# A change to a kernel

A Trainium2 kernel in Tile. Each change is traced through the code before it is run; then its result is given, and at the end why.

## The reference

~~~python
import numpy as np
def setup_inputs():
    batch, m, k, n = 16, 512, 512, 512
    return {
        "a": np.random.randn(batch, k, m).astype(np.float32),
        "b": np.random.randn(batch, n, k).astype(np.float32),
    }
def reference(a: np.ndarray, b: np.ndarray) -> np.ndarray:
    return np.matmul(a.transpose(0, 2, 1), b.transpose(0, 2, 1)).astype(np.float32)
import numpy as _np_drawn
_drawn = setup_inputs
def setup_inputs():
    _np_drawn.random.seed(27415084)
    return _drawn()
~~~

## The kernel

This version passes the check below.

~~~python
from contextlib import ExitStack
import concourse.bass as bass
import concourse.tile as tile
from concourse import bass_utils, mybir
from concourse.masks import make_identity
from concourse._compat import with_exitstack
@with_exitstack
def kernel_body(
    ctx: ExitStack,
    tc: tile.TileContext,
    a: bass.AP,
    b: bass.AP,
    out: bass.AP,
):
    nc = tc.nc
    P = 128
    B, K, M = a.shape
    _, N, _ = b.shape
    KO = K // P
    KJ = KO // 2
    MO = M // P
    NR = 2 * N // P
    assert B % 2 == 0 and B > 8
    f32 = mybir.dt.float32
    cdt = mybir.dt.bfloat16
    a_v = a.rearrange("b (ki ko) m -> b ki ko m", ko=KO)
    b_v = b.rearrange("(p g) (ni r) k -> p (g ni) r k", g=2, r=NR)
    out_v = out.rearrange("b (mi mo) n -> b mi mo n", mo=MO)
    LOADS = 4
    PAIRS = 3
    OUTS = 5
    LAG = 3
    TAIL = 3
    H = B // 2
    STORED = H - (H - OUTS) + 1
    stored = tc.alloc_semaphore("stored")
    all_stored = nc.sync.alloc_register("all_stored")
    with tc.tile_critical():
        sb = lambda name, shape, dt: ctx.enter_context(nc.sbuf_tensor(name, shape, dt))
        ps = lambda name, shape, dt: ctx.enter_context(nc.psum_tensor(name, shape, dt))
        sem = tc.alloc_semaphore
        a_sb = [sb(f"a_sb{s}", [P, KO, M], f32) for s in range(LOADS)]
        b_sb = [sb(f"b_sb{s}", [P, NR, K], f32) for s in range(PAIRS)]
        o_sb = [sb(f"o_sb{s}", [P, 2, MO, N], f32) for s in range(OUTS)]
        a_bf = [sb(f"a_bf{s}", [P, KO, M], cdt) for s in range(2)]
        b_bf = sb("b_bf", [P, NR, K], cdt)
        bt_sb = [sb(f"bt_sb{s}", [P, KJ, N], f32) for s in range(2)]
        identity = sb("identity", [P, P], f32)
        bt_ps = ps("bt_ps", [P, KJ, NR, P], f32)
        o_ps = [ps(f"o_ps{s}", [P, MO // 2, N], f32) for s in range(2)]
        a_in = [sem(f"a_in{s}") for s in range(LOADS)]
        b_in = [sem(f"b_in{s}") for s in range(PAIRS)]
        o_out = [sem(f"o_out{s}") for s in range(OUTS)]
        turned = sem("turned")
        summed = sem("summed")
        last_go = sem("last_go")
        id_go = sem("id_go")
        bc_go = sem("bc_go")
        bt_go = sem("bt_go")
        ac_go = sem("ac_go")
        od_go = sem("od_go")
        oa_go = sem("oa_go")
        def store(eng, j, part=slice(0, 2)):
            eng.dma_start(
                out_v[2 * j + part.start:2 * j + part.stop].rearrange("b p mo n -> p b mo n"),
                o_sb[j % OUTS][:, part],
            ).then_inc(o_out[j % OUTS] if j + OUTS < H else stored, 16)
        def run_sp(sp):
            for i in range(B):
                for p in ([0] if i == 0 else [(i + 1) // 2] if i % 2 and i + 1 < B else []):
                    if p >= PAIRS:
                        sp.wait_ge(turned, p - PAIRS + 1)
                    sp.dma_start(b_sb[p % PAIRS][:], b_v[p]).then_inc(b_in[p % PAIRS], 16)
                s, use = i % LOADS, i // LOADS
                if use:
                    sp.wait_ge(summed, MO * (i - LOADS) + 1)
                if i % 2 == 0 and i // 2 >= OUTS:
                    sp.wait_ge(o_out[i // 2 % OUTS], 16 * (i // 2 // OUTS))
                sp.dma_start(a_sb[s][:], a_v[i]).then_inc(a_in[s], 16)
            for j in range(H - TAIL, H - 1):
                sp.wait_ge(summed, MO * (2 * j + 2) + 3)
                store(sp, j)
            sp.wait_ge(summed, MO * (B - 1) + 3)
            store(sp, H - 1, slice(0, 1))
            sp.wait_ge(last_go, 3)
            store(sp, H - 1, slice(1, 2))
            sp.reg_mov(all_stored, 16 * STORED)
        def run_pool(pool):
            pool.sem_inc(od_go, 1)
            pool.sem_inc(oa_go, 1)
            pool.memset(identity[:], 0.0).then_inc(id_go, 1)
            pool.wait_ge(id_go, 1)
            pool.affine_select(
                out=identity[:],
                in_=identity[:],
                compare_op=mybir.AluOpType.not_equal,
                fill=1.0,
                base=0,
                pattern=[[-1, P]],
                channel_multiplier=1,
            ).then_inc(id_go, 1)
        def cast_a(act, i):
            s = i % LOADS
            act.wait_ge(a_in[s], 16 * (i // LOADS + 1))
            act.copy(a_bf[i % 2][:], a_sb[s][:]).then_inc(ac_go, 1)
        def copy_out(eng, i, rm, go):
            q = rm if isinstance(rm, int) else rm.stop - 1
            eng.wait_ge(summed, MO * i + q + 1)
            copy = eng.copy if eng is nc.scalar else eng.tensor_copy
            h = q // 2
            p = rm - 2 * h if isinstance(rm, int) else slice(None)
            copy(o_sb[i // 2 % OUTS][:, i % 2, rm, :], o_ps[h][:, p, :]).then_inc(go, 1)
        def run_dve(dve):
            def cast_b(p, h):
                n = 3 if h and p + 1 == H else 1
                r = slice(h * NR // 2, (h + 1) * NR // 2)
                dve.wait_ge(b_in[p % PAIRS], 16 * (p // PAIRS + 1))
                dve.tensor_copy(b_bf[:, r, :], b_sb[p % PAIRS][:, r, :]).then_inc(bc_go, n)
            def turn(p, g):
                if g == 0:
                    dve.wait_ge(turned, p + 1)
                dve.tensor_copy(
                    bt_sb[g][:].rearrange("p j (ni r) -> p j ni r", r=NR),
                    bt_ps[:].rearrange("p j r (g ni) -> p g j ni r", g=2)[:, g],
                ).then_inc(bt_go, 1)
            cast_b(0, 0)
            cast_b(0, 1)
            turn(0, 0)
            for p in range(H):
                if p + 1 < H:
                    cast_b(p + 1, 0)
                copy_out(dve, 2 * p, slice(0, 2), od_go)
                turn(p, 1)
                if p + 1 < H:
                    cast_b(p + 1, 1)
                    copy_out(dve, 2 * p + 1, slice(0, 2), od_go)
                    turn(p + 1, 0)
            copy_out(dve, B - 1, slice(0, 2), last_go)
        def run_act(act):
            cast_a(act, 0)
            for i in range(B - 1):
                cast_a(act, i + 1)
                copy_out(act, i, slice(2, 4), oa_go)
                j, odd = divmod(i - LAG, 2)
                if odd and 0 <= j < H - TAIL:
                    store(act, j)
            copy_out(act, B - 1, 2, last_go)
            copy_out(act, B - 1, 3, last_go)
        def run_pe(pe):
            def take(s, n=1):
                pe.wait_ge(s, n).then_inc(s, -n)
            def turn(h):
                take(bc_go)
                w = b_bf[:].bitcast(f32).rearrange("p r (pk j) -> p r j pk", j=KJ)
                for j in range(KJ):
                    for r in range(h * NR // 2, (h + 1) * NR // 2):
                        last = pe.transpose(bt_ps[:, j, r, :], w[:, r, j, :], identity[:])
                if h:
                    last.then_inc(turned, 1)
            def half(x, h):
                a_r = a_bf[x][:].rearrange("p rk (pm rm) -> p rk rm pm", rm=MO)
                bt_h = bt_sb[x][:].bitcast(cdt).rearrange("p j (n h) -> p j h n", h=2)
                if h == 0:
                    if x == 0:
                        take(bt_go)
                    take(ac_go)
                take((od_go, oa_go)[h])
                for q in range(2):
                    for rk in range(KO):
                        last = pe.matmul(
                            o_ps[h][:, q, :],
                            a_r[:, rk, 2 * h + q, :],
                            bt_h[:, rk // 2, rk % 2, :],
                            start=(rk == 0),
                            stop=(rk == KO - 1),
                        )
                    last.then_inc(summed, 1)
            pe.wait_ge(id_go, 2)
            turn(0)
            turn(1)
            with pe.Fori(0, H) as _i:
                half(0, 0)
                half(0, 1)
                take(bt_go)
                turn(0)
                half(1, 0)
                turn(1)
                half(1, 1)
        run_sp(nc.sync)
        run_pool(nc.gpsimd)
        run_dve(nc.vector)
        run_act(nc.scalar)
        run_pe(nc.tensor)
    nc.sync.wait_ge(stored, nc.sync.snap(all_stored))
_INS = ['a', 'b']
_OUTS = [((16, 512, 512), 'float32')]
def kernel(**inputs):
    import numpy as _np
    import concourse.bacc as _bacc
    import concourse.tile as _tile
    from concourse import mybir as _mybir
    from concourse.bass_utils import run_bass_kernel_spmd as _run
    nc = _bacc.Bacc("TRN2", target_bir_lowering=False, num_devices=1)
    arrays, args = {}, []
    for name in _INS:
        a = _np.ascontiguousarray(inputs[name])
        if a.dtype.kind in "iu":
            a = a.astype(_np.int64)
        arrays[f"in_{name}_dram"] = a
        args.append(nc.dram_tensor(f"in_{name}_dram", a.shape, _mybir.dt.from_np(a.dtype), kind="ExternalInput").ap())
    for i, (shape, dtype) in enumerate(_OUTS):
        dt = _mybir.dt.from_np(_np.dtype(dtype))
        args.append(nc.dram_tensor(f"out_{i}_dram", shape, dt, kind="ExternalOutput").ap())
    with _tile.TileContext(nc) as tc:
        kernel_body(tc, *args)
    r = _run(nc, [arrays], core_ids=[0])
    got = tuple(r.results[0][f"out_{i}_dram"] for i in range(len(_OUTS)))
    return got[0]
~~~

## The check

Each version is built for the chip and then run in the instruction-level simulator with its race detector on. The run must end, and the outputs must be finite and agree with the reference within bounds. A version can fail by a data race, a semaphore race, a deadlock, NaN or inf, wrong values, a read of memory that it has not written, or a refusal by the build. The simulator fills memory that was never written with NaN and refuses most reads of bytes that still belong to an earlier tile. Tile gives a tile its slot at its first write; tiles of one tag take their slots in the order in which the code first writes them, while other ready work may be reordered; a deadlock over slots is found when the kernel is built.

## Change 1, to the kernel above

~~~diff
--- before.py
+++ after.py
@@ -32,7 +32,7 @@
     LAG = 3
     TAIL = 3
     H = B // 2
-    STORED = H - (H - OUTS) + 1
+    STORED = H - (H - OUTS) + 2
     stored = tc.alloc_semaphore("stored")
     all_stored = nc.sync.alloc_register("all_stored")
     with tc.tile_critical():
@@ -54,23 +54,27 @@
         turned = sem("turned")
         summed = sem("summed")
         last_go = sem("last_go")
+        end_go = sem("end_go")
         id_go = sem("id_go")
         bc_go = sem("bc_go")
         bt_go = sem("bt_go")
         ac_go = sem("ac_go")
         od_go = sem("od_go")
         oa_go = sem("oa_go")
-        def store(eng, j, part=slice(0, 2)):
+        def store(eng, j, part=slice(0, 2), mo=slice(0, MO)):
             eng.dma_start(
-                out_v[2 * j + part.start:2 * j + part.stop].rearrange("b p mo n -> p b mo n"),
-                o_sb[j % OUTS][:, part],
+                out_v[2 * j + part.start:2 * j + part.stop, :, mo].rearrange("b p mo n -> p b mo n"),
+                o_sb[j % OUTS][:, part, mo],
             ).then_inc(o_out[j % OUTS] if j + OUTS < H else stored, 16)
         def run_sp(sp):
             for i in range(B):
                 for p in ([0] if i == 0 else [(i + 1) // 2] if i % 2 and i + 1 < B else []):
                     if p >= PAIRS:
                         sp.wait_ge(turned, p - PAIRS + 1)
-                    sp.dma_start(b_sb[p % PAIRS][:], b_v[p]).then_inc(b_in[p % PAIRS], 16)
+                    for r in (slice(0, 1), slice(1, NR)) if p == 0 else (slice(0, NR),):
+                        sp.dma_start(
+                            b_sb[p % PAIRS][:, r, :], b_v[p][:, r, :]
+                        ).then_inc(b_in[p % PAIRS], 16)
                 s, use = i % LOADS, i // LOADS
                 if use:
                     sp.wait_ge(summed, MO * (i - LOADS) + 1)
@@ -82,8 +86,10 @@
                 store(sp, j)
             sp.wait_ge(summed, MO * (B - 1) + 3)
             store(sp, H - 1, slice(0, 1))
-            sp.wait_ge(last_go, 3)
-            store(sp, H - 1, slice(1, 2))
+            sp.wait_ge(last_go, 2)
+            store(sp, H - 1, slice(1, 2), slice(0, MO - 1))
+            sp.wait_ge(end_go, 1)
+            store(sp, H - 1, slice(1, 2), slice(MO - 1, MO))
             sp.reg_mov(all_stored, 16 * STORED)
         def run_pool(pool):
             pool.sem_inc(od_go, 1)
@@ -114,7 +120,7 @@
             def cast_b(p, h):
                 n = 3 if h and p + 1 == H else 1
                 r = slice(h * NR // 2, (h + 1) * NR // 2)
-                dve.wait_ge(b_in[p % PAIRS], 16 * (p // PAIRS + 1))
+                dve.wait_ge(b_in[p % PAIRS], 16 * (p // PAIRS + (2 if p % PAIRS == 0 else 1)))
                 dve.tensor_copy(b_bf[:, r, :], b_sb[p % PAIRS][:, r, :]).then_inc(bc_go, n)
             def turn(p, g):
                 if g == 0:
@@ -145,7 +151,7 @@
                 if odd and 0 <= j < H - TAIL:
                     store(act, j)
             copy_out(act, B - 1, 2, last_go)
-            copy_out(act, B - 1, 3, last_go)
+            copy_out(act, B - 1, 3, end_go)
         def run_pe(pe):
             def take(s, n=1):
                 pe.wait_ge(s, n).then_inc(s, -n)
~~~

### Trace

1. The diff, in order:
   - `STORED` goes from `H - (H - OUTS) + 1` to `+ 2`. It feeds the final wait on `stored`.
   - A new semaphore `end_go`.
   - `store` gains `mo`, which slices dim 2 of `out_v` and of `o_sb`.
   - The load of `b_v[0]` becomes two DMAs (r 0:1 and 1:8), both on `b_in[0]`.
   - The last image's store is split: `last_go` is waited to 2, then mo 0:3 is stored; `end_go` is waited to 1, then mo 3:4.
   - `cast_b` waits `16 * (p // PAIRS + 2)` when `p % PAIRS == 0`.
   - ScalarE's final copy increments `end_go` instead of `last_go`.

2. Constants: B=16, H=8, KO=4, KJ=2, MO=4, NR=8, PAIRS=3, OUTS=5, TAIL=3.

3. `STORED`. Does the count match the stores that increment `stored`? The choice is `o_out[j % OUTS] if j + OUTS < H else stored`, so j=0,1,2 use `o_out` and j=3..7 use `stored`. ScalarE issues j<5, so j=3 and j=4 there; that needs i=2j+4, at most 12, inside `range(B - 1)`. SP issues j=5 and j=6 whole, and j=7 in three parts: image 14, image 15 mo 0:3, image 15 mo 3:4. The total is 2+2+3 = 7. The formula gives 8-3+2 = 7, a wait for 112. The wait is for the full sum, so no intermediate value can satisfy it.

4. `store` defaults. With `mo=slice(0, 4)` the expression `out_v[..., :, mo]` names the same elements as before. With slice(0,3) both sides are [128,1,3,512]; with slice(3,4) both are [128,1,1,512]. `out_v` is `b mi mo n` with row mi*4+mo, and `o_sb` is indexed [p, image, mo, n], so mo has the same meaning on both sides. The last dim is contiguous and partitions come from dim 0 of `o_sb`. Parts 0:3 and 3:4 are disjoint in DRAM, so two stores in flight write no common byte.

5. The b load. `b_v` is `p (g ni) r k` with ni=64, so `b_v[0]` is [128,8,512]. The pieces `[:, 0:1, :]` and `[:, 1:8, :]` match `b_sb[0]` slices of 1 and 7 rows; together they cover r=0..7 exactly once. Runs are at least 2 KiB. Only p=0 takes the split branch; the other pairs issue one DMA over 0:8.

6. Can `cast_b` pass before both pieces land? The Trainium skill's page on DMA bandwidth and descriptors warns that two DMAs in flight on one semaphore let an intermediate value mix their completions. Values on `b_in[0]`:
   - p=0: two DMAs, sum 32; the wait is 16*(0+2)=32, the full sum, so both have landed.
   - p=3: adds 16, sum 48; the wait is 16*(1+2)=48.
   - p=6: adds 16, sum 64; the wait is 16*(2+2)=64.
   Other slots: p=1,4,7 wait 16,32,48 on `b_in[1]`, which receives 16 each; p=2,5 wait 16,32. All agree.

7. Could p=3's increment help satisfy the wait for 32? SP issues p=3 after `sp.wait_ge(turned, 1)`. `turned` rises at the end of `turn(1)` on TensorE, after two `take(bc_go)`, so after `cast_b(0, 0)` and `cast_b(0, 1)` have both passed their waits and completed. The reload therefore follows both reads of `b_sb[0]` and both waits. At p=6 the wait is turned>=4, which follows the casts of p=3 in the same way.

8. The end. What increments `last_go`? `copy_out(dve, B - 1, slice(0, 2), last_go)` once and `copy_out(act, B - 1, 2, last_go)` once: sum 2. SP's wait for 2 needs both. The DVE copy writes `o_sb[2][:, 1, 0:2, :]`, ScalarE's writes `[:, 1, 2, :]`; the store reads `[:, 1:2, 0:3]`. Every byte read is covered.

9. `end_go`: one increment, by `copy_out(act, B - 1, 3, end_go)`. There q=3, h=1, p=1; it waits summed>=64, reads `o_ps[1][:, 1, :]` and writes `o_sb[2][:, 1, 3, :]`. The store of mo 3:4 follows `sp.wait_ge(end_go, 1)`. While the first store reads mo 0:3, ScalarE may be writing mo 3: the bytes in each partition are disjoint, so nothing collides.

10. PSUM at the end. ScalarE reads q=2 (bank 0 of `o_ps[1]`) once summed>=63, while TensorE writes q=3 in the next 2 KiB bank. The q=3 read needs summed=64, TensorE's last increment. DVE reads the other tensor, `o_ps[0]`. No two engines share a bank.

11. Image 14's store still waits summed>=63. That value requires half(1,0) and half(1,1) of the last trip, which took `od_go` and `oa_go` from the copies of image 14, so `o_sb[2][:, 0]` is complete.

12. Deadlock? SP waits last_go, then end_go; ScalarE's last two copies wait only on `summed`, and TensorE's last half waits on nothing from these stores. In the first trip both b pieces are issued before `a_v[0]` with no wait before them, so `cast_b(0, 0)` reaches 32. `bc_go` counts are untouched: the n=3 extra on the last cast still feeds the last trip's two turns.

13. Forecast: `end_go` is allocated before use and only one semaphore is added; no on-chip tensor grows. The riskiest new access is `cast_b(0, 0)` reading two DMAs that share `b_in[0]`, closed by the wait of 32, the full sum, with slot 0's later waits moved to 48 and 64. The split final store is closed by `last_go` at 2 and `end_go` at 1. A pass is expected.

Verdict before the run: it passes the check (chance of passing: 95 in 100).

### Result

The version passed the check. It also gave the right result on a Trainium2 chip.

## Why change 1 passed

A near version failed with a semaphore race:

~~~text
SemaphoreRace: Activation (I-278) increments semaphore 115:last_go from 2 to 3 and is not ordered after SP (I-109)'s wait for it >= 2, which can be met by DVE (I-207) (incremented it to 1) and also by this update: on hardware the wait may pass after either.
~~~

From that version to this one:

~~~diff
--- before.py
+++ after.py
@@ -55,4 +55,5 @@
         summed = sem("summed")
         last_go = sem("last_go")
+        end_go = sem("end_go")
         id_go = sem("id_go")
         bc_go = sem("bc_go")
@@ -88,5 +89,5 @@
             sp.wait_ge(last_go, 2)
             store(sp, H - 1, slice(1, 2), slice(0, MO - 1))
-            sp.wait_ge(last_go, 3)
+            sp.wait_ge(end_go, 1)
             store(sp, H - 1, slice(1, 2), slice(MO - 1, MO))
             sp.reg_mov(all_stored, 16 * STORED)
@@ -151,5 +152,5 @@
                     store(act, j)
             copy_out(act, B - 1, 2, last_go)
-            copy_out(act, B - 1, 3, last_go)
+            copy_out(act, B - 1, 3, end_go)
         def run_pe(pe):
             def take(s, n=1):
~~~

The fragile place is the split final store, where SP now stores mo 0:3 of image 15 while ScalarE may still be copying mo 3.

`sp.wait_ge(last_go, 2)` is safe because only `copy_out(dve, B - 1, slice(0, 2), last_go)` and `copy_out(act, B - 1, 2, last_go)` increment `last_go`. Two is the whole sum, so the wait needs both. `copy_out(act, B - 1, 3, end_go)` counts elsewhere, and `sp.wait_ge(end_go, 1)` has one producer.

The near version gave that copy `last_go` too, with SP waiting for 2 and then 3. The message names Activation (I-278) raising `last_go` from 2 to 3, unordered after SP's wait for >= 2, which DVE (I-207) and this update can also meet. I-278 is likely the q=3 copy. The rule behind the message: an increment that a wait for at least a count did not count, and whose amount could help meet it in place of one that it counted, must be ordered after the wait or after the increments that the wait counted. The kernel before the change shared `last_go` among three copies but waited once, for all 3.

The split b load keeps the same rule: `b_in[0]` reaches 32 for p=0 and the wait is 32; p=3's increment comes only after `sp.wait_ge(turned, p - PAIRS + 1)`. `STORED` is 7, matching seven stores counted on `stored`.

The trace in hindsight. The forecast was right. Steps 8 and 9 decided it: two increments on `last_go` against a wait for 2, one on `end_go` against a wait for 1. Steps 6 and 7 close the shared `b_in[0]`, with sums 32, 48, 64 equal to the waits; step 3's 112 recounts as 7 times 16.

Step 13 ranked the `b_in[0]` read as riskiest; the near version failed at the final store instead, which the trace also closed. The result settles the doubts about two DMAs on one semaphore and about storing beside ScalarE's last copy, in the simulator with its race detector; the chip run separately gave right values. No step rested on left-out lines.

To carry over. When a final store is split so that part of it starts earlier, list every increment on the semaphore it waits for: the earlier wait must need all of them that could help meet it, except those ordered after it or after the increments it counts, and a producer that it does not need, whose increment could help meet it in place of one it counts and that is ordered after neither, should count on a semaphore of its own.
